# A change to a kernel

A Trainium2 kernel in raw Bass. Each change is traced through the code before it is run; then its result is given, and at the end why.

## The inputs

From the reference program:

~~~python
D_MODEL = 1024
BATCH = 1
SEQ = 1024
DEPTH = 2
DEC_BATCH = 8
DEC_SEQ = 8
PAST_LEN = 1024
PAGE_SIZE = 128
H_A = 4
DH_A = D_MODEL // 8
W_A = H_A * DH_A
CHUNK_A = 64
DH = 64
ROT_DIM = DH // 4
ROPE_THETA = 500000.0
BLK = 128
DIL_WINDOWS = (128, 512, 2048)
DIL_RATES = (1, 4, 16)
N_DIL = 3
H_B = D_MODEL // (2 * DH)
W_B = H_B * DH
H_C = D_MODEL // DH
KV_C = 2
WIN_C = 128
D_FF = 4 * D_MODEL
N_AB = (DEPTH + 1) // 2
N_C = DEPTH // 2
ALPHA = (2.0 * DEPTH) ** 0.25
BETA = (8.0 * DEPTH) ** -0.25
LN_EPS = 1e-5
IN_AB = 4 * W_A + 2 * H_A + 3 * N_DIL * W_B
OUT_AB = W_A + W_B
IN_C = (H_C + 2 * KV_C) * DH
OUT_C = H_C * DH
kernel_name = 'hybrid_mlstm_dilated_swa_decoder_step'
_drawn_inputs = setup_inputs
def setup_inputs(seed: int = 0) -> dict:
    key = jax.random.key(seed)
    ks = jax.random.split(key, 24)
    def nrm(k, shape, scale):
        return jax.random.normal(k, shape, jnp.float32) * scale
    b_gate = jnp.concatenate([nrm(ks[10], (N_AB, H_A), 0.1),
                              jnp.linspace(3.0, 6.0, H_A, dtype=jnp.float32)[None, :] + nrm(ks[11], (N_AB, H_A), 0.1)], axis=-1)
    return {
        'x_prompt': nrm(ks[0], (BATCH, SEQ, D_MODEL), 1.0),
        'x_sample': nrm(ks[1], (DEC_BATCH, DEC_SEQ, D_MODEL), 1.0),
        'state_mlstm_C': nrm(ks[2], (N_AB, DEC_BATCH, H_A, DH_A, DH_A), DH_A ** -0.5),
        'state_mlstm_n': nrm(ks[3], (N_AB, DEC_BATCH, H_A, DH_A), 0.5),
        'state_mlstm_m': nrm(ks[4], (N_AB, DEC_BATCH, H_A), 1.0),
        'cache_dil1_kv': nrm(ks[5], (N_AB, DEC_BATCH, min(DIL_WINDOWS[0], PAST_LEN), 2, H_B, DH), 1.0),
        'cache_dil2_kv': nrm(ks[6], (N_AB, DEC_BATCH, min(DIL_WINDOWS[1], PAST_LEN), 2, H_B, DH), 1.0),
        'cache_dil3_kv': nrm(ks[7], (N_AB, DEC_BATCH, min(DIL_WINDOWS[2], PAST_LEN), 2, H_B, DH), 1.0),
        'cache_swa_kv': nrm(ks[8], (N_C, DEC_BATCH, min(WIN_C, PAST_LEN), 2, KV_C, DH), 1.0),
        'w_in_ab': nrm(ks[9], (N_AB, D_MODEL, IN_AB), D_MODEL ** -0.5),
        'b_gate_ab': b_gate,
        'w_out_ab': nrm(ks[12], (N_AB, OUT_AB, D_MODEL), BETA * OUT_AB ** -0.5),
        'w_in_c': nrm(ks[13], (N_C, D_MODEL, IN_C), D_MODEL ** -0.5),
        'sinks_c': nrm(ks[14], (N_C, H_C), 0.5),
        'w_out_c': nrm(ks[15], (N_C, OUT_C, D_MODEL), BETA * OUT_C ** -0.5),
        'ln1_g': 1.0 + nrm(ks[16], (DEPTH, D_MODEL), 0.05),
        'ln1_b': nrm(ks[17], (DEPTH, D_MODEL), 0.02),
        'ln2_g': 1.0 + nrm(ks[18], (DEPTH, D_MODEL), 0.05),
        'ln2_b': nrm(ks[19], (DEPTH, D_MODEL), 0.02),
        'w_up': nrm(ks[20], (DEPTH, D_MODEL, D_FF), D_MODEL ** -0.5),
        'w_down': nrm(ks[21], (DEPTH, D_FF, D_MODEL), BETA * D_FF ** -0.5),
    }
def setup_inputs(seed=0):
    import zlib
    import numpy as np
    out = dict(_drawn_inputs(seed))
    spreads = {}
    factors = {'sinks_c': 8.0}
    for name, (base, spread) in spreads.items():
        noise = np.random.default_rng([zlib.crc32(name.encode()), seed]).standard_normal(out[name].shape)
        drawn = base * np.exp(spread * noise) if base else spread * noise
        out[name] = __import__('jax').numpy.asarray(drawn.astype(out[name].dtype))
    for name, factor in factors.items():
        out[name] = (out[name] * factor).astype(out[name].dtype)
    return out
~~~

## The kernel

This version passes the check below. Parts that the changes do not touch are left out, as marked.

~~~python
# ... lines 1 to 3 stand in the diff
from concourse import mybir
F32 = mybir.dt.float32
F32R = mybir.dt.float32r
ALU = mybir.AluOpType
ACT = mybir.ActivationFunctionType
AX = mybir.AxisListType
P = 128
D = 1024
KT = D // P
SEQ = 1024
NT = SEQ // P
BD, TD = 8, 8
NS = BD * TD
PAST = 1024
HA, DA = 4, 128
WA = HA * DA
HB, DH = 8, 64
WB = HB * DH
NG = 3
# ... lines 23 to 35 left out
def constants():
# ... lines 37 to 83 left out
    at, cols = {}, 0
    for name, a in c.items():
        at[name] = (cols, a.shape[1])
# ... lines 87 to 92 left out
    def __init__(self, sem, per=1, credit=0, pre=0):
        self.sem, self.per, self.credit, self.pre = sem, per, credit, pre
# ... lines 95 to 98 left out
class Phase:
    def __init__(self, nc, env):
        self.nc, self.env, self.stack, self.given = nc, env, ExitStack(), []
    def enter_context(self, manager):
        self.given.append(self.stack.enter_context(manager))
        return self.given[-1]
# ... lines 105 to 140 left out
        self.full_sem, self.free_sem, self.at, used = [], [], {}, {}
# ... lines 142 to 157 left out
        b, before = self.at[key]
        return self.full_sem[b], before + 1
    def free(self, *key):
        b, before = self.at[key]
        return self.free_sem[b], before + 1
    def empty(self, *key):
        b, before = self.at[key]
        return self.free_sem[b], before
@own_semaphores
def attention(nc, env, name, groups, cfg):
    H, QW, KW, swa = cfg["heads"], cfg["qw"], cfg["kw"], cfg["sinks"] is not None
    CHUNKS, SLOTS = cfg["chunks"], cfg["slots"]
    ZW = sum(w for w, _ in CHUNKS)
    COL = [sum(w for w, _ in CHUNKS[:c]) for c in range(len(CHUNKS))]
    NCH = len(CHUNKS)
# ... lines 173 to 177 left out
    TILES = NT + 1
    N = TILES * len(groups)
    HALVES = H // 8
    tiled = cfg["x_tiles"] is not None
# ... lines 182 to 197 left out
    def uses():
        for n in range(-2, N):
# ... lines 200 to 227 left out
            if attends(n):
                for b in range(HALVES):
# ... lines 230 to 241 stand in the diff
        rt_loaded = sem("rt_loaded")
        o_stored = [sem(f"o_stored{i}") for i in range(2)]
        kv_stored = [sem(f"kv_stored{i}") for i in range(6)]
        s_stored, sink_loaded = sem("s_stored"), sem("sink_loaded")
        x_hi, x_lo, w_hi, w_lo = sem("x_hi"), sem("x_lo"), sem("w_hi"), sem("w_lo")
        max_ready, exp_done, roped = (sem(nm) for nm in ("max_ready", "exp_done", "roped"))
# ... lines 248 to 273 stand in the diff
            if swa:
                own = prob[:, :, :].rearrange("p h k -> p (h k)").rearrange("p (k n) -> p k n", k=KT)
                return (*cfg["slots"], own)[c]
# ... lines 277 to 285 stand in the diff
            return src[:, halves_of_k[half], :] if tiled else src
        def x_count(n):
            return sum(16 for m in range(n % 2, n + 1, 2) if m >= given)
        def kv_parts(n):
            i, keep = n % TILES, group(n)["kv_tiles"]
# ... lines 291 to 296 left out
        with nc.Block() as block:
            @block.sync
            def _(sp):
                def load_x(n):
                    i = n % TILES
                    if tiled:
                        sp.dma_start(xn[n % 2][:, :], cfg["x_tiles"][n // TILES, i]).then_inc(x_loaded[n % 2], 16)
                        return
# ... lines 305 to 314 stand in the diff
                    g, i = group(n), n % TILES
# ... lines 316 to 319 left out
                def store_o(n):
                    g, i = group(n), n % TILES
# ... lines 322 to 328 left out
                if swa:
                    sp.dma_start(sinkb[:, :], cfg["sinks"].to_broadcast([P, H])).then_inc(sink_loaded, 16)
                if swa:
                    for ready in cfg["x_stored"]:
                        sp.wait_ge(*ready)
# ... lines 334 to 348 stand in the diff
                    if attends(n - 1):
                        for b in range(HALVES):
                            sp.wait_ge(*banks.free(n - 1, "o" if swa else "back", b))
                        store_o(n - 1)
                    if (n + 1) % TILES == NT and n + 2 < N:
                        sp.wait_ge(*lo_count((n + 2) // TILES, 0, 1))
                        cfg["load_chunk"](sp, (n + 2) // TILES, 2, staged((n + 2) // TILES, 2))
# ... lines 356 to 370 left out
                    if follow and n == 2:
                        for c in range(2):
                            sp.wait_ge(*lo_count(0, c, 1))
                        for u in range(4):
                            follow["load_w"](sp, u)
                    if n + 1 < N:
# ... lines 377 to 382 left out
                        if i == 1 and g + 1 < len(groups):
                            load_rope(g + 1)
                            for c in range(2):
                                sp.wait_ge(*lo_count(g, 1 + c, 1))
                                cfg["load_chunk"](sp, g + 1, c, staged(g + 1, c))
                        if i == 1 and g + 1 == len(groups) and cfg["prefetch"]:
                            for c in range(NCH):
                                sp.wait_ge(*lo_count(g, c, 1))
# ... lines 391 to 403 left out
            def _(pe):
# ... lines 405 to 442 left out
                        transposes([oT[0][:, 4 * b + u, :] for u in range(4)], P, n, "back", b)
# ... lines 444 to 459 stand in the diff
                            passes = sample_passes(xT[n % 2][0][:, k, :], hi, lo, k == KT - 1)
                        for q, (xp, wp, w) in enumerate(passes):
                            last = pe.matmul(bank(n, "z", c)[0:w, 0:CHUNKS[c][0]], xp, wp,
# ... lines 463 to 519 left out
            def _(act):
                def evacuate(dst, cols, *key):
                    act.wait_ge(*banks.full(*key))
                    nc.scalar.copy(dst, bank(*key)[:, 0:cols]).then_inc(banks.free(*key)[0], 1)
                def x_out(n):
                    rows = rows_of(n)
                    if tiled:
                        act.wait_ge(x_loaded[n % 2], x_count(n))
                        if n >= 2:
                            act.wait_ge(*banks.full(n - 2, "z", NCH - 1))
                    for half in range(2):
                        if not tiled:
                            act.wait_ge(*banks.full(n, "x", half))
                        nc.scalar.copy(xT[n % 2][0][:, halves_of_k[half], 0:rows], raw_x(n, half)[:, :, 0:rows]).then_inc(x_hi, 1)
                def round_weights(g, c):
                    act.wait_ge(cfg["w_sems"][g][c], 16)
# ... lines 536 to 542 stand in the diff
                        if h % 4 == 0:
                            act.wait_ge(max_ready, index(n) * (H // 4) + h // 4 + 1)
                        e = nc.scalar.activation(prob[:, h, 0:w], prob[:, h, 0:w], ACT.Exp, bias=nmx[:, h:h + 1], scale=SCALE,
                                                 accum_out=o[:, MX + H + h:MX + H + h + 1])
                        if h % 2 and not swa:
                            e.then_inc(exp_done, 1)
# ... lines 549 to 556 stand in the diff
                        x_out(1)
                for n in range(-1, N):
                    if attends(n):
                        exponentials(n)
                    if n + 1 < N and (n + 1) % TILES == NT and n + 2 < N:
                        for c in range(2):
                            round_weights((n + 2) // TILES, c)
# ... lines 564 to 567 left out
                    if follow and n == NT - 1:
                        act.wait_ge(*banks.full(NT, "z", NCH - 1))
# ... lines 570 to 587 left out
            def _(dve):
# ... lines 589 to 591 left out
                    ins.then_inc(dve_step, 1)
                    dve.wait_ge(dve_step, steps[0])
# ... lines 594 to 608 stand in the diff
                    dve.wait_ge(*banks.full(n, "z", c))
                    at = 0
                    for kind, a, w in CHUNKS[c][1]:
# ... lines 612 to 614 left out
                        if n >= back and not attends(n - back):
                            dve.wait_ge(s_stored, 32 * ((n - back) // TILES + 1))
# ... lines 617 to 646 left out
                def maxima(n, part):
                    w, o = P * spans(n), osb[index(n) % 2]
                    mask = cst(group(n)["mask"])[:, 2 * P - w:2 * P]
                    if swa and n == 0 and part == 0:
                        dve.wait_ge(*lo_count(0, 2, 1))
# ... lines 652 to 683 left out
                def scale_probs(n, part):
                    w, o, hs = P * spans(n), osb[n % 2], slice(8 * part, 8 * part + 8)
# ... lines 686 to 688 left out
                    dve.tensor_tensor(prob[:, hs, 0:w], prob[:, hs, 0:w],
                                      rden[:, hs].rearrange("p (h o) -> p h o", o=1).broadcast_to([P, 8, w]), ALU.mult).then_inc(scaled, 1)
# ... lines 691 to 698 stand in the diff
                        maxima(n, 0)
                    if attends(n - 1) and not swa:
                        o_out(n - 1)
                    if n >= 0 and n % TILES == NT and n + 1 < N:
                        rest_of_weights((n + 1) // TILES, 2)
# ... lines 704 to 737 left out
def mlstm(nc, env, cfg):
    EDGES = cfg["edges"]
    NCH, U = len(EDGES) - 1, 4
    KINDS = (("q", 0, WA), ("k", WA, 2 * WA), ("v", 2 * WA, 3 * WA), ("o", 3 * WA, 4 * WA), ("gate", 4 * WA, 4 * WA + 2 * HA))
    Q_T, K_T, G_T, C_T = 0, 1, 2, 3
    w_sems, cst = cfg["w_sems"], env["cst"]
# ... lines 744 to 748 left out
    with ExitStack() as ctx:
        def sb(nm, shape, dt=F32):
            return ctx.enter_context(nc.sbuf_tensor(f"m_{nm}", shape, dt))
        def sem(nm):
            return env["sems"].enter_context(nc.semaphore(f"m_{nm}"))
        xn = [sb(f"xn{i}", [P, D]) for i in range(2)]
# ... lines 755 to 769 left out
        cols = sb("cols", [P, P])
# ... lines 771 to 773 left out
        kw = sb("kw", [P, HA, P])
# ... lines 775 to 781 left out
        W_AT = [EDGES[c + 1] - EDGES[c] for c in range(NCH)]
        late = ExitStack()
        def sb_late(nm, shape):
            return late.enter_context(nc.sbuf_tensor(f"m_{nm}", shape, F32))
# ... lines 786 to 802 left out
        with ExitStack() as first:
            w_raw = [first.enter_context(nc.sbuf_tensor(f"m_w{c}_raw", [P, KT, W_AT[c]], F32)) for c in range(3)] + cfg["raw"]
# ... lines 805 to 810 left out
        w_hi, w_lo, x_hi, x_lo = sem("w_hi"), sem("w_lo"), Count(sem("x_hi"), 2), Count(sem("x_lo"), 2)
        z_full, z_free = Count(sem("z_full"), NCH), Count(sem("z_free"), NCH, credit=2)
        abs_ready, log_ready, z_ready = (Count(sem(s)) for s in ("abs_ready", "log_ready", "z_ready"))
        rows_ready, d_full, s_full = (Count(sem(s)) for s in ("rows_ready", "d_full", "s_full"))
        cols_ready, masked, w_ready, sw_ready = (Count(sem(s)) for s in ("cols_ready", "masked", "w_ready", "sw_ready"))
# ... lines 816 to 821 stand in the diff
        loaded, m0_loaded, s_cleared = sem("s_loaded"), sem("s_m0_loaded"), sem("s_cleared")
# ... lines 823 to 828 left out
        def ps(nm):
            return ctx.enter_context(nc.psum_tensor(f"m_{nm}", [P, 512], F32))
# ... lines 831 to 842 left out
        def raw_x(par, half, rows=P):
# ... lines 844 to 850 left out
        halves_of_k = [slice(0, KT // 2), slice(KT // 2, KT)]
        with nc.Block() as block:
            @block.sync
            def _(sp):
                later_tiles = cfg["x"][1:NT + 1].rearrange("(i two) p c -> two i p c", two=2)
                def load(par, tile):
                    sp.dma_start(xn[par][:, :], tile).then_inc(x_loaded[par], 16)
                sp.dma_start(biasb[:, :], cfg["bias"].to_broadcast([P, 2 * HA])).then_inc(bias_loaded, 16)
                load(0, cfg["x"][0])
                for half, ks in enumerate(halves_of_k):
                    cfg["load_first"](sp, ks, w_raw[0][:, ks, :], first_half if half == 0 else w_sems[0])
# ... lines 862 to 870 left out
                def load_state():
                    sp.wait_ge(z_full.sem, z_full.done(NT, NCH - 1))
# ... lines 873 to 879 stand in the diff
                        load(par ^ 1, later_tiles[par, i + 1])
                    elif par == 1:
# ... lines 882 to 884 left out
                sp.wait_ge(x_lo.sem, x_lo.done(0, 1))
# ... lines 886 to 914 left out
            def _(pe):
                def project(n, par, chunks):
                    for c in chunks:
                        pe.wait_ge(z_free.sem, z_free.done(n, c, back=2))
                        for k in range(KT):
                            if isinstance(n, int) and n == 0 and k % (KT // 2) == 0:
                                pe.wait_ge(w_lo, 2 * c + k // (KT // 2) + 1)
                            hi, lo = w_high[c][:, k, :], w_low[c][:, k, :]
# ... lines 923 to 930 left out
                def sample_transposes():
                    pe.wait_ge(z_free.sem, z_free.done(NT, NCH - 1))
# ... lines 933 to 1037 left out
            def _(act):
# ... lines 1039 to 1041 left out
                def x_out(i, par, rows=P):
                    act.wait_ge(x_loaded[par], 16 * (i + 1))
                    for half in range(2):
                        nc.scalar.copy(xT_hi[par][:, 4 * half:4 * half + 4, 0:rows], raw_x(par, half, rows)).then_inc(x_hi.sem, 1)
                def round_weights(c):
                    for half, ks in enumerate(halves_of_k):
                        act.wait_ge(first_half if c == half == 0 else w_sems[c], 16)
                        nc.scalar.copy(w_high[c][:, ks, :], w_raw[c][:, ks, :]).then_inc(w_hi, 1)
# ... lines 1050 to 1061 left out
                def step(i, par, n):
# ... lines 1063 to 1066 left out
                    nc.scalar.copy(frow[:, :], tbank(par, G_T)[32:32 + HA, 0:P]).then_inc(t_free.sem, 1)
# ... lines 1068 to 1071 left out
                    nc.scalar.copy(cols[:, :], tbank(par, C_T)[:, 0:P]).then_inc(t_free.sem, 1)
# ... lines 1073 to 1085 left out
                    nc.scalar.copy(num_in[:, HA - 1, :], wide(ps_o, 1, HA - 1)).then_inc(num_copied.sem, 1)
# ... lines 1087 to 1108 left out
                nc.scalar.copy(s_cols[:, :], ps_t[1][:, 0:P]).then_inc(cols_out, 1)
# ... lines 1110 to 1116 left out
                for hh in range(2):
                    mine = slice(hh * NS, (hh + 1) * NS)
# ... lines 1119 to 1124 stand in the diff
                nc.scalar.copy(nout[:, :], ps_d[0:BD * HA, 0:P]).then_inc(nT_out, 1)
            @block.gpsimd
            def _(pool):
# ... lines 1128 to 1147 left out
                pool.wait_ge(z_full.sem, z_full.done(NT, NCH - 1))
# ... lines 1149 to 1154 left out
                pool.memset(qz[:, :, :, :], 0.0).then_inc(s_cleared, 1)
                pool.wait_ge(s_cleared, 1)
# ... lines 1157 to 1162 stand in the diff
                def link(ins):
                    steps[0] += 1
# ... lines 1165 to 1170 left out
                def z_out(n, par, chunks):
                    for c in chunks:
                        dve.wait_ge(z_full.sem, z_full.done(n, c))
                        src, lo = zbank(par, c), EDGES[c]
                        sample = isinstance(n, int) and n == NT
                        held = NS if sample else P
                        for kind, a, b in KINDS:
# ... lines 1178 to 1183 left out
                            elif kind == "v":
                                heads = slice((a - V0) // DA, (b - V0) // DA)
# ... lines 1186 to 1206 left out
                def x_rest(n, par, sample=False):
                    for half in range(2):
                        ks = slice(4 * half, 4 * half + 4)
                        dve.wait_ge(x_hi.sem, x_hi.done(n, half))
                        held = NS if sample else P
                        dst = xT_hi[par][:, ks, NS:2 * NS] if sample else xT_lo[par][:, ks, :]
                        dve.tensor_tensor(dst, raw_x(par, half, held), xT_hi[par][:, ks, 0:held].bitcast(F32), ALU.subtract).then_inc(x_lo.sem, 1)
                def rest_of_weights(c):
                    for half, ks in enumerate(halves_of_k):
                        dve.wait_ge(w_hi, 2 * c + half + 1)
                        dve.tensor_tensor(w_low[c][:, ks, :], w_raw[c][:, ks, :], w_high[c][:, ks, :].bitcast(F32), ALU.subtract).then_inc(w_lo, 1)
                def gates(n, par):
                    dve.wait_ge(z_free.sem, z_free.done(n, NCH - 1))
# ... lines 1220 to 1379 left out
    for half in range(2):
# ... lines 1381 to 1402 left out
def window_sample_and_projection(nc, env, cfg, prior_psum, prior):
# ... lines 1404 to 1431 left out
    with ExitStack() as ctx:
        def sb(nm, shape, dt=F32):
            return ctx.enter_context(nc.sbuf_tensor(f"wp_{nm}", shape, dt))
        def sem(nm):
            return env["sems"].enter_context(nc.semaphore(f"wp_{nm}"))
# ... lines 1437 to 1453 left out
        mT = [[sb(f"mT{i}_{x}", [P, KT, P], F32R) for x in ("hi", "lo")] for i in range(2)]
        wo = [sb(f"wo_{x}", [P, KT, D], F32R) for x in ("hi", "lo")]
# ... lines 1456 to 1478 left out
        ob_stored, m_hi, m_lo, w_hi, w_lo = (sem(x) for x in ("ob_stored", "m_hi", "m_lo", "w_hi", "w_lo"))
# ... lines 1480 to 1484 left out
        def ahead(n):
            return n - (NTT - X_AHEAD)
        def staged(u):
            return (mlp_tiles["unit3"][:, :] if u == 3 else W[:, u * 2048:(u + 1) * 2048]).rearrange("p (k n) -> p k n", n=512)
# ... lines 1489 to 1502 left out
        def rest_of_weights(dve, u):
            dve.wait_ge(w_hi, u + 1)
            dve.tensor_tensor(w_unit(wo[1], u), staged(u), w_unit(wo[0], u).bitcast(F32), ALU.subtract).then_inc(w_lo, 1)
# ... lines 1506 to 1525 left out
                def load_x(n):
                    sp.dma_start(acc[n][0:rows_of(n), :], cfg["x"][n * P:n * P + rows_of(n), :]).then_inc(x_loaded[n % 2], 16)
# ... lines 1528 to 1542 left out
                        cfg["prefetch"](mlp_tiles)(sp)
# ... lines 1544 to 1789 left out
        return dict(load_w=load_w, load_mix=load_mix, load_samples=load_samples, weights=weights, rest_of_weights=rest_of_weights,
                    mix_out=mix_out, mix_rest=mix_rest, emit=emit)
@own_semaphores
def sample_and_projection(nc, env, cfg):
# ... lines 1794 to 1796 left out
    BLOCKS = ((0,), (1, 2, 3, 4), (5, 6, 7, 8))
    COL = {0: 8, 1: 0, 2: 1, 3: 2, 4: 3, 5: 4, 6: 5, 7: 6, 8: 7}
# ... lines 1799 to 1821 left out
    with ExitStack() as ctx:
        def sb(nm, shape, dt=F32):
            return ctx.enter_context(nc.sbuf_tensor(f"sp_{nm}", shape, dt))
        def ps(nm):
            return ctx.enter_context(nc.psum_tensor(f"sp_{nm}", [P, 512], F32))
        def sem(nm):
            return env["sems"].enter_context(nc.semaphore(f"sp_{nm}"))
# ... lines 1829 to 1856 left out
        mT = [sb(f"mT_{x}", [P, KT, P], F32R) for x in ("hi", "lo")]
        wo = [sb(f"wo_{x}", [P, KT, D], F32R) for x in ("hi", "lo")]
# ... lines 1859 to 1871 left out
        w_hi, w_lo, q_ready, max_ready, e_done, m_hi = (
            sem(nm) for nm in ("w_hi", "w_lo", "q_ready", "max_ready", "e_done", "m_hi"))
# ... lines 1874 to 1881 left out
        with nc.Block() as block:
# ... lines 1883 to 1901 left out
                def load_x(n):
                    src = cfg["x"][n * P:(n + 1) * P, :] if n < NT else cfg["xs"]
                    sp.dma_start(xt[0:rows_of(n), :], src).then_inc(x_loaded, 16)
# ... lines 1905 to 1971 left out
            def _(pe):
# ... lines 1973 to 1999 left out
                def project(n, c):
# ... lines 2001 to 2003 left out
                    for c in (c,):
# ... lines 2005 to 2008 left out
                        for k in range(KT):
                            hi, low = (w[:, k, c * 512:(c + 1) * 512] for w in wo)
# ... lines 2011 to 2094 left out
                act.wait_ge(cfg["w_sem"], 16)
# ... lines 2096 to 2136 left out
            def _(dve):
# ... lines 2138 to 2189 left out
                def mix_rest(n):
                    rows = rows_of(n)
                    for half in range(2):
                        dve.wait_ge(m_hi, 2 * n + half + 1)
                        ks = slice(4 * half, 4 * half + 4)
# ... lines 2195 to 2209 left out
                def rest_of_weights(c):
                    cs = slice(c * 512, (c + 1) * 512)
                    dve.wait_ge(w_hi, c + 1)
                    dve.tensor_tensor(wo[1][:, :, cs], cfg["w"][:, :, cs], wo[0][:, :, cs].bitcast(F32), ALU.subtract).then_inc(w_lo, 1)
# ... lines 2214 to 2221 left out
                for n in range(NTT + 2):
# ... lines 2223 to 2254 left out
                    if n == NTT:
                        ff["x_rest"](dve, 3)
# ... lines 2257 to 2260 left out
            ff["emit"](block)
NTOK = SEQ + NS
# ... lines 2263 to 2268 stand in the diff
FT = FG // P
X_AHEAD = 4
def mlp_tensors(nc, name, sb_of, order):
    shapes = {"acc8": ([P, D], F32), "eps": ([P, 1], F32), "stage": ([P, 4 * D], F32), "unit3": ([P, 2 * D], F32)}
    for x in ("hi", "lo"):
        shapes[f"up_{x}"], shapes[f"dn_{x}"] = ([P, KT, FG], F32R), ([P, FT, D], F32R)
        for c, (_, w) in enumerate(TOK_CHUNKS):
# ... lines 2276 to 2284 left out
    return {nm: sb_of.enter_context(nc.sbuf_tensor(f"{name}_{nm}", *shapes[nm]))
            for key in order for nm in (small if key == "small" else [key])}
def mlp(nc, env, name, cfg, tiles):
# ... lines 2288 to 2293 left out
    def sem(nm):
        return env["sems"].enter_context(nc.semaphore(f"{name}_{nm}"))
    up_flat, dn_flat_raw = cfg["up_raw"], cfg["dn_raw"]
    up_raw, dn_raw = up_flat.rearrange("p (k n) -> p k n", n=FG), dn_flat_raw.rearrange("p (f n) -> p f n", f=FT)
    up, dn = ([tiles[f"{w}_{x}"] for x in ("hi", "lo")] for w in ("up", "dn"))
    xT = [[tiles[f"xT{c}_{x}"] for x in ("hi", "lo")] for c in range(len(TOK_CHUNKS))]
    acc = cfg["acc"] + ([tiles["acc8"][:, :]] if len(cfg["acc"]) == NT else [])
    hT = [[tiles[f"hT{i}_{x}"] for x in ("hi", "lo")] for i in range(2)]
# ... lines 2302 to 2309 left out
    ahead = cfg["ahead"]
# ... lines 2311 to 2313 left out
    def load_x(sp, n):
        sp.dma_start(acc[n][0:rows_of(n), :], cfg["x"][n * P:n * P + rows_of(n), :]).then_inc(x_loaded[n], 16)
# ... lines 2316 to 2339 left out
        for half in range(2):
# ... lines 2341 to 2346 left out
    def x_out(act, n):
        for half in range(2):
            act.wait_ge(t_full, 2 * n + half + 1)
            nc.scalar.copy(x_part(0, half, n), ps_d[2 * (n % 2) + half][:, :].rearrange("p (k t) -> p k t", t=P)[:, :, 0:rows_of(n)])\
                .then_inc(t_free, 1)
    def x_rest(dve, n):
        for half in range(2):
            dve.wait_ge(t_free, 2 * n + half + 1)
            dve.tensor_tensor(x_part(1, half, n), ps_d[2 * (n % 2) + half][:, :].rearrange("p (k t) -> p k t", t=P)[:, :, 0:rows_of(n)],
                              as32(x_part(0, half, n)), ALU.subtract).then_inc(x_split, 1)
# ... lines 2357 to 2369 left out
    def emit(block):
# ... lines 2371 to 2398 left out
        def _(pe):
            def hidden_unit(n, b):
                f, (t0, w) = unit(b)
                pe.wait_ge(relu_done.sem, relu_done.done(n, b, back=3))
                x_hi, x_lo = xT[b // FT]
# ... lines 2404 to 2412 left out
            def down_part(n, par, b, weights, starts, stops):
                m, c = ORDER[b // 2], b % 2
                bank = ps_d[(n % 2 * DN + b) % 4 if isinstance(n, int) else (par * DN + b) % 4]
                for f in range(FT):
                    hi, lo = (w[:, f * D + c * 512:f * D + (c + 1) * 512] for w in weights)
# ... lines 2418 to 2546 left out
        def _(dve):
# ... lines 2548 to 2620 left out
            dve.tensor_tensor(last_dn[1], last_dn_raw, as32(last_dn[0]), ALU.subtract).then_inc(last_lo, 1)
# ... lines 2622 to 2632 left out
    return dict(load_x=load_x, x_transposes=x_transposes, x_out=x_out, x_rest=x_rest, first_up_high=first_up_high, first_up_low=first_up_low, emit=emit)
def program(nc, a, o):
    with ExitStack() as ctx:
        def dram(nm, shape):
            return nc.dram_tensor(nm, shape, F32, kind="Internal").ap()
        def sem(nm):
            return ctx.enter_context(nc.semaphore(nm))
        consts = ctx.enter_context(nc.sbuf_tensor("consts", [P, RESIDENT], F32))
        front = ctx.enter_context(ExitStack())
        m_edges = (0, 3 * P, 6 * P, 10 * P, 13 * P, 4 * WA + 2 * HA)
        with ExitStack() as early:
            m_raw = [early.enter_context(nc.sbuf_tensor(f"m_w{c}_raw", [P, KT, m_edges[c + 1] - m_edges[c]], F32)) for c in (3, 4)]
        with ExitStack() as early:
# ... lines 2646 to 2651 stand in the diff
        og = [dram(f"og{g}", (SEQ, SROW)) for g in range(NG)]
        zs = dram("zs", (NS, 3 * NG * WB))
        mix = dram("mix", (SEQ + NS, D))
# ... lines 2655 to 2660 left out
        w_sems = {}
        def load_chunk(eng, dst, c, name, ranges, src):
            if name not in w_sems:
                w_sems[name] = [sem(f"w_{name}{i}") for i in range(len(ranges))]
            c0, width = ranges[c]
            eng.dma_start(dst, src.rearrange("(k p) n -> p k n", p=P)[:, :, c0:c0 + width]).then_inc(w_sems[name][c], 16)
        def load_staged(eng, slots, chunks, name, ranges, src):
            for c in chunks:
                load_chunk(eng, slots[:, :, c % 2 * 512:c % 2 * 512 + ranges[c][1]], c, name, ranges, src)
        def load_group(eng, g, chunks):
            load_staged(eng, w_group, chunks, f"g{g}", group_ranges(g), w_in)
        def load_m(eng, c, dst):
            load_chunk(eng, dst, c, "m", m_ranges, w_in)
        def load_m_first(eng, ks, dst, loaded):
            c0, width = m_ranges[0]
# ... lines 2676 to 2681 stand in the diff
        w_sems["m"] = [sem(f"w_m{c}") for c in range(len(m_ranges))]
        mlstm(nc, env, dict(
# ... lines 2684 to 2691 stand in the diff
            out_rows = out_p.rearrange("s two h d -> s two (h d)")
            def kv_rows(i, par, which):
# ... lines 2694 to 2714 left out
            return dict(rate=rate, mask="m_pair" if rate == 16 else "m_dil", rope=a["rope"][g], out=og[g], kv_tiles=("last", "odd", "all")[g],
                        kv_rows=kv_rows, spread=spread, store_sample=store_sample, copy_sample=copy_sample)
        wo_sem0 = sem("wo_loaded0")
        def prefetch_wo0(sp):
            sp.dma_start(w_group[:, :, :], a["w_out_ab"][0].rearrange("(k p) n -> p k n", p=P)).then_inc(wo_sem0, 16)
        attention(nc, env, "g", [dilated(g) for g in range(NG)], dict(
            heads=HB, qw=WB, kw=WB, sinks=None, x_tiles=a["xT"], w=w_group, w_sems=[w_sems[f"g{g}"] for g in range(NG)], out_norm=False,
            chunks=[(WB, [("qk", 0, WB)]), (WB, [("qk", WB, WB)]), (WB, [("v", 0, WB)])], slots=[0, 512], x_given=(), prefetch=prefetch_wo0, follow=None,
            load_chunk=lambda sp, g, c, dst: load_chunk(sp, dst, c, f"g{g}", group_ranges(g), w_in)))
        x_mid = [dram(f"x_mid{i}", (SEQ + NS, D)) for i in range(2)]
        zs_c = dram("zs_c", (NS, (HC + 2 * KVC) * DH))
        mixT_c = dram("mixT_c", (NT, P, D))
        mix_c = dram("mix_c", (NS, D))
# ... lines 2728 to 2745 left out
        def windowed():
# ... lines 2747 to 2759 left out
            attention(nc, env, "c", [dict(
                rate=1, mask="m_swa", rope=a["rope"][0], out=mixT_c, kv_tiles="last",
                kv_rows=lambda i, par, which: [out_p[:, which, :]], spread=spread, store_sample=store_sample, copy_sample=copy_sample)],
                dict(heads=HC, qw=HC * DH, kw=KVC * DH, sinks=a["sinks_c"][0:1, :], x_tiles=None, x=x_mid[1][0:SEQ, :],
                     xs=x_mid[1][SEQ:SEQ + NS, :], w_sems=[w_sems["c"]], out_norm=True, x_given=[w_group[:, n, :] for n in range(2)],
                     chunks=[(2 * KVC * DH, [("qk", HC * DH, KVC * DH), ("v", 0, KVC * DH)]), (512, [("qk", 0, 512)]), (512, [("qk", 512, 512)])],
                     slots=c_slots, prefetch=None, follow=projection, x_stored=[(f_sems[0][2], 16 * 5), (f_sems[0][3], 16 * 4)],
                     load_chunk=lambda sp, g, c, dst: load_chunk(sp, dst, c, "c", c_ranges, a["w_in_c"][0])))
        c_ranges = [(HC * DH, 2 * KVC * DH), (0, 512), (512, 512)]
        w_sems["c"] = [sem(f"w_c{c}") for c in range(len(c_ranges))]
# ... lines 2770 to 2774 left out
        sample_and_projection(nc, env, dict(
# ... lines 2776 to 2779 left out
            caches=[a[f"cache_dil{g + 1}_kv"][0] for g in range(NG)], zs=zs, mix=mix, og=og, w=w_group, w_sem=wo_sem0, x=xp, xs=xs,
            out=x_mid[0], g=a["ln1_g"][0:1, :], b=a["ln1_b"][0:1, :]))
        key_stack.close()
        def second_mlp(tiles, psum, x_ready, bank2_free):
            return feed_forward(1, tiles, acc=[w_group[:, n, :] for n in range(NT)], up_raw=tiles["stage"][:, 0:2 * D],
                                dn_raw=tiles["stage"][:, 2 * D:4 * D], psum=psum, ahead=X_AHEAD, x_ready=x_ready, bank2_free=bank2_free,
                                prefetch=lambda sp: None)
# ... lines 2787 to 2832 left out
~~~

## The check

Each version is built for the chip and then run in the instruction-level simulator with its race detector on. The run must end, and the outputs must be finite and agree with the reference within bounds. A version can fail by a data race, a semaphore race, a deadlock, NaN or inf, wrong values, a read of memory that it has not written, or a refusal by the build. The simulator fills memory that was never written with NaN and refuses most reads of bytes that still belong to an earlier tile. The race detector takes semaphore waits and drains, with what follows from them, as order. Queue order serves between TensorE's matmuls and transposes, except in the row-tile case below; on another engine it does not order a compute instruction's write after an earlier compute instruction's read, whatever the distance. It also counts as data races, when nothing orders them, two engines on one PSUM bank and 32-partition quadrant, reads included; two matmuls from different row tiles of one tiling mode into one bank and quadrant; and two Pool instructions in which different Q7 cores both read or both write the same 16 partitions, the cores being counted from each operand's start partition. A wait on an engine's compute instruction covers its earlier compute instructions. Most reads of SBUF or PSUM bytes last written under another tensor's name are refused, padding included.

## Change 1, to the kernel above

~~~diff
--- before.py
+++ after.py
@@ -1,3 +1,4 @@
+import math
 from contextlib import ExitStack
 import numpy as np
 import concourse.bass as bass
@@ -230,12 +231,15 @@
                     yield (n, "o", b), "c"
     with ExitStack() as ctx:
         def sb(nm, shape, dt=F32):
+            taken[0] += 4 * math.prod(shape[1:])
             return ctx.enter_context(nc.sbuf_tensor(f"{name}_{nm}", shape, dt))
         def ps(nm):
             return ctx.enter_context(nc.psum_tensor(f"{name}_{nm}", [P, 512], F32))
         def sem(nm):
             return env["sems"].enter_context(nc.semaphore(f"{name}_{nm}"))
-        given = len(cfg["x_given"])
+        taken = [0]
+        given_first = 1 if tiled else 0
+        given = given_first or len(cfg["x_given"])
         psum = [ps(f"ps_{'aaaabbcc'[b]}{b}") for b in range(8)]
         banks = Banks(sem, {"a": 4, "b": 2, "c": 2}, uses())
         x_loaded = [sem(f"x_loaded{i}") for i in range(2)]
@@ -248,26 +252,39 @@
         sk_ready, sink_done, dve_step, scaled = sem("sk_ready"), sem("sink_done"), sem("dve_step"), sem("scaled")
         follow = cfg["follow"](psum, banks) if cfg["follow"] else None
         xT = [[sb(f"xT{i}_{x}", [P, KT, P], F32R) for x in ("hi", "lo")] for i in range(2)]
+        if tiled:
+            xn = [sb(f"xn{i}", [P, D])[:, :] for i in range(2)]
         prob = sb("prob", [P, H, 2 * P])
         qk = [sb(f"qk{i}", [P, QW + KX]) for i in range(2)]
         v = [sb(f"v{i}", [P, KW]) for i in range(3)]
         kT = [sb(f"kT{i}", [P, UT, P]) for i in range(2)]
         if swa:
             sb("gap", [P, 97])
-        w_parts = [sb(f"w_{x}", [P, KT, ZW], F32R) for x in ("hi", "lo")]
+        w_all = [sb(f"w_{x}", [P, KT, ZW - given_first * CHUNKS[0][0]], F32R) for x in ("hi", "lo")]
         halves_of_k = [slice(0, KT // 2), slice(KT // 2, KT)]
         pT = sb("pT", [P, 2 * H, P])
         oT = [sb(f"oT{i}", [P, PAIRS, P]) for i in range(2 if swa else 1)]
         MX = 0 if swa else H * DH
         osb = [sb(f"o{i}", [P, MX + 2 * H]) for i in range(2)]
         qT = sb("qT", [P, QT, P])
-        xn = [t[:, :] for t in cfg["x_given"]] or [sb(f"xn{i}", [P, D])[:, :] for i in range(2)]
+        if not tiled:
+            xn = [t[:, :] for t in cfg["x_given"]]
         rt = [sb(f"rt{i}", [P, NT, 32]) for i in range(min(2, len(groups)))]
         rt_s = sb("rt_s", [P, 32])
         nmx = sb("nmx", [P, H])
         rot = sb("rot", [P, 2 * NROPE * 16])
         if swa:
             sinkb, sink8, sk, rden = (sb(nm, [P, H]) for nm in ("sinkb", "sink8", "sk", "rden"))
+        if tiled:
+            sb("gap", [P, (FIRST_PARTS - taken[0]) // 4])
+            w_first = [sb(f"w0_{x}", [P, KT, CHUNKS[0][0]], F32R) for x in ("hi", "lo")]
+        def w_part(x, c):
+            if given_first and c == 0:
+                return w_first[x]
+            at = COL[c] - given_first * CHUNKS[0][0]
+            return w_all[x][:, :, at:at + CHUNKS[c][0]]
+        def made(g, c):
+            return given_first and g == 0 and c == 0
         def bank(*key):
             return psum[banks.at[key][0]]
         def staged(g, c):
@@ -277,9 +294,9 @@
             at = SLOTS[(g * NCH + c) % len(SLOTS)]
             return cfg["w"][:, :, at:at + CHUNKS[c][0]]
         def hi_count(g, c, half):
-            return 2 * (g * NCH + c) + half + 1
+            return 2 * (g * NCH + c - given_first) + half + 1
         def lo_count(g, c, half):
-            return w_lo, 2 * (NCH * g + c) + half + 1
+            return w_lo, 2 * (NCH * g + c - given_first) + half + 1
         def raw_x(n, half):
             src = xn[n % 2] if tiled else bank(n, "x", half)
             src = src.rearrange("p (k t) -> p k t", t=P)
@@ -305,10 +322,10 @@
                     src = cfg["x"][i * P:(i + 1) * P, :] if i < NT else cfg["xs"]
                     sp.dma_start(xn[n % 2][0:rows_of(n), :], src).then_inc(x_loaded[n % 2], 16)
                 def x_used(n):
-                    if tiled:
-                        sp.wait_ge(x_lo, 2 * n + 2)
-                    else:
+                    if not tiled:
                         sp.wait_ge(*banks.full(n, "x", 1))
+                    elif n >= given_first:
+                        sp.wait_ge(x_lo, 2 * (n - given_first) + 2)
                 def load_rope(g):
                     sp.dma_start(rt[g % 2][:, :, :], groups[g]["rope"].rearrange("n p c -> p n c")).then_inc(rt_loaded, 16)
                 def store_kv(n):
@@ -334,15 +351,12 @@
                     for c in (1, 2):
                         cfg["load_chunk"](sp, 0, c, staged(0, c))
                 else:
-                    load_x(0)
+                    cfg["load_chunk"](sp, 0, 2, staged(0, 2))
                 load_rope(0)
                 sp.dma_start(rt_s[0:NS, :], cst("rope_s", DRAM=True)[0:NS, :]).then_inc(rt_loaded, 16)
                 if not swa:
                     load_x(1)
                 env["sems"].clear_spent(sp)
-                if not swa:
-                    sp.wait_ge(*lo_count(0, 0, 1))
-                    cfg["load_chunk"](sp, 0, 2, staged(0, 2))
                 x_used(0)
                 load_x(2)
                 for n in range(-1, N):
@@ -444,16 +458,15 @@
                 def project(n, c):
                     rows = rows_of(n)
                     if c == 0:
-                        if tiled:
-                            pe.wait_ge(x_lo, 2 * n + 2)
+                        if tiled and n >= given_first:
+                            pe.wait_ge(x_lo, 2 * (n - given_first) + 2)
                         for half in () if tiled else range(2):
                             pe.wait_ge(*banks.free(n, "x", half))
                     begin(n, "z", c)
-                    cols = slice(COL[c], COL[c] + CHUNKS[c][0])
                     for k in range(KT):
-                        if n % TILES == 0 and k % (KT // 2) == 0:
+                        if n % TILES == 0 and k % (KT // 2) == 0 and not made(n // TILES, c):
                             pe.wait_ge(*lo_count(n // TILES, c, k // (KT // 2)))
-                        hi, lo = (w[:, k, cols] for w in w_parts)
+                        hi, lo = (w_part(x, c)[:, k, :] for x in range(2))
                         if rows == P:
                             passes = [(*xw, P) for xw in split_passes((xT[n % 2][0][:, k, :], hi), (xT[n % 2][1][:, k, :], lo))]
                         else:
@@ -536,7 +549,7 @@
                     if g:
                         act.wait_ge(*banks.full(g * TILES - 1, "z", c))
                     for ks in halves_of_k:
-                        nc.scalar.copy(w_parts[0][:, ks, COL[c]:COL[c] + CHUNKS[c][0]], staged(g, c)[:, ks, :]).then_inc(w_hi, 1)
+                        nc.scalar.copy(w_part(0, c)[:, ks, :], staged(g, c)[:, ks, :]).then_inc(w_hi, 1)
                 def exponentials(n):
                     w, o = P * spans(n), osb[index(n) % 2]
                     for h in range(H):
@@ -549,8 +562,9 @@
                         if swa and h % 8 == 7:
                             act.wait_ge(sk_ready, 2 * n + h // 8 + 1)
                             nc.scalar.activation(sk[:, h - 7:h + 1], sk[:, h - 7:h + 1], ACT.Exp).then_inc(sink_done, 1)
-                round_weights(0, 0)
-                x_out(0)
+                if not tiled:
+                    round_weights(0, 0)
+                    x_out(0)
                 for c in range(1, NCH):
                     round_weights(0, c)
                     if swa and c == 1:
@@ -594,15 +608,14 @@
                 def x_rest(n):
                     rows = rows_of(n)
                     for half, ks in enumerate(halves_of_k):
-                        dve.wait_ge(x_hi, 2 * n + half + 1)
+                        dve.wait_ge(x_hi, 2 * (n - given_first) + half + 1)
                         dst = xT[n % 2][1][:, ks, :] if rows == P else xT[n % 2][0][:, ks, NS:2 * NS]
                         last = dve.tensor_tensor(dst, raw_x(n, half)[:, :, 0:rows], xT[n % 2][0][:, ks, 0:rows].bitcast(F32), ALU.subtract)
                         last.then_inc(x_lo if tiled else banks.free(n, "x", half)[0], 1)
                 def rest_of_weights(g, c):
-                    cols = slice(COL[c], COL[c] + CHUNKS[c][0])
                     for half, ks in enumerate(halves_of_k):
                         dve.wait_ge(w_hi, hi_count(g, c, half))
-                        dve.tensor_tensor(w_parts[1][:, ks, cols], staged(g, c)[:, ks, :], w_parts[0][:, ks, cols].bitcast(F32),
+                        dve.tensor_tensor(w_part(1, c)[:, ks, :], staged(g, c)[:, ks, :], w_part(0, c)[:, ks, :].bitcast(F32),
                                           ALU.subtract).then_inc(w_lo, 1)
                 def z_out(n, c):
                     rows = rows_of(n)
@@ -691,8 +704,9 @@
                 if swa:
                     dve.wait_ge(sink_loaded, 16)
                     dve.tensor_scalar(sink8[:, :], sinkb[:, :], 1.0 / SCALE, None, ALU.mult)
-                rest_of_weights(0, 0)
-                x_rest(0)
+                if not tiled:
+                    rest_of_weights(0, 0)
+                    x_rest(0)
                 rest_of_weights(0, 1)
                 for n in range(-1, N):
                     if attends(n):
@@ -816,6 +830,8 @@
         kw_ready, sig_ready, all_full, num_copied = (Count(sem(s)) for s in ("kw_ready", "sig_ready", "all_full", "num_copied"))
         ga_ready = Count(sem("ga_ready"))
         first_half = sem("first_half")
+        next_x, next_hi = sem("next_x"), sem("next_hi")
+        ahead = cfg["ahead"]
         state_ready = Count(sem("state_ready"), 1, credit=1)
         exp_gate = Count(sem("exp_gate"))
         dve_step = sem("dve_step")
@@ -873,7 +889,7 @@
                     for k in range(4):
                         sp.dma_start(C0[:, 2 * k:2 * k + 2, :, :].rearrange("p b h e -> p (b h) e"),
                                      cfg["C0"][2 * k:2 * k + 2].rearrange("b h d e -> d (b h) e")).then_inc(loaded, 16)
-                    cfg["prefetch"](sp)
+                    cfg["prefetch"](sp, next_x)
                 def step(i, par, n, more):
                     if more:
                         sp.wait_ge(x_lo.sem, x_lo.done(n + 1, 1))
@@ -1119,6 +1135,11 @@
                     nc.scalar.activation(ecol_2[mine, 0:2], s_cols[mine, 96 + hh:96 + HA:2], ACT.Exp)
                     last = nc.scalar.activation(ecol_2[mine, 2:4], s_cols[mine, 64 + hh:64 + HA:2], ACT.Exp, scale=-1.0)
                 last.then_inc(ecol_out, 1)
+                act.wait_ge(ahead["w_sem"], 16)
+                for ks in halves_of_k:
+                    nc.scalar.copy(ahead["w"][0][:, ks, :], ahead["w_raw"][:, ks, :]).then_inc(next_hi, 1)
+                act.wait_ge(next_x, 16)
+                nc.scalar.copy(ahead["x"][0][:, :, :].rearrange("p k t -> p (k t)"), ahead["x_raw"][:, :]).then_inc(next_hi, 1)
                 act.wait_ge(nq_full, 1)
                 nc.scalar.copy(s_num_in[:, :, :].rearrange("p u e -> p (u e)"), ps_o[:, 0:2 * P]).then_inc(num_out, 1)
                 act.wait_ge(nT_full, 1)
@@ -1157,6 +1178,12 @@
                 pool.wait_ge(ecol_out, 1)
                 pool.tensor_tensor(s_kw[:, :, :], z[0][0:NS, WA:2 * WA].rearrange("p (h d) -> p h d", d=P),
                                    ecol_k[:, :].rearrange("p (h o) -> p h o", o=1).broadcast_to([NS, HA, P]), ALU.mult).then_inc(kw_out, 1)
+                for half, ks in enumerate(halves_of_k):
+                    pool.wait_ge(next_hi, half + 1)
+                    pool.tensor_tensor(ahead["w"][1][:, ks, :], ahead["w_raw"][:, ks, :], ahead["w"][0][:, ks, :].bitcast(F32), ALU.subtract)
+                pool.wait_ge(next_hi, 3)
+                pool.tensor_tensor(ahead["x"][1][:, :, :].rearrange("p k t -> p (k t)"), ahead["x_raw"][:, :],
+                                  ahead["x"][0][:, :, :].rearrange("p k t -> p (k t)").bitcast(F32), ALU.subtract)
             @block.vector
             def _(dve):
                 steps, base, s_steps = [0], [0], [0]
@@ -2263,6 +2290,7 @@
 NPAD = (NT + 1) * P
 ORDER = (0, 1, NT) + tuple(range(2, NT))
 EARLY = 4
+FIRST_PARTS = 135 * 1024
 TOK_CHUNKS = [(0, 384), (384, 384), (768, 320)]
 FG = 256
 NFG = FF // FG
@@ -2646,6 +2674,14 @@
             m_low = [early.enter_context(nc.sbuf_tensor(f"m_w{c}_lo", [P, KT, m_edges[c + 1] - m_edges[c]], F32R)) for c in (3, 4)]
             m_xT_lo = early.enter_context(nc.sbuf_tensor("m_xT1_lo", [P, KT, P], F32R))
         w_group = front.enter_context(nc.sbuf_tensor("w_group", [P, KT, 2 * WB], F32))
+        with ExitStack() as early:
+            g_x = [early.enter_context(nc.sbuf_tensor(f"g_first_x_{x}", [P, KT, P], F32R)) for x in ("hi", "lo")]
+            for x in ("hi", "lo"):
+                early.enter_context(nc.sbuf_tensor(f"g_second_x_{x}", [P, KT, P], F32R))
+            g_x_raw = early.enter_context(nc.sbuf_tensor("g_first_x", [P, D], F32))
+        with ExitStack() as early:
+            early.enter_context(nc.sbuf_tensor("g_in_front", [P, FIRST_PARTS // 4], F32))
+            g_w0 = [early.enter_context(nc.sbuf_tensor(f"g_first_w_{x}", [P, KT, WB], F32R)) for x in ("hi", "lo")]
         def cst(nm, DRAM=False):
             c0, w = CONST_AT[nm]
             return (a["const"] if DRAM else consts)[:, c0:c0 + w]
@@ -2676,6 +2712,10 @@
             eng.dma_start(dst, w_in.rearrange("(k p) n -> p k n", p=P)[:, ks, c0:c0 + width]).then_inc(loaded, 16)
         def group_ranges(g):
             return [(QB0 + j * NG * WB + g * WB, WB) for j in range(3)]
+        def prefetch_first(sp, x_sem):
+            load_group(sp, 0, (0,))
+            sp.dma_start(g_x_raw[:, :], a["xT"][0, 0]).then_inc(x_sem, 16)
+            load_group(sp, 0, (1,))
         m_ranges = [(a, b - a) for a, b in zip(m_edges, m_edges[1:])]
         for g in range(NG):
             w_sems[f"g{g}"] = [sem(f"w_g{g}_{c}") for c in range(3)]
@@ -2684,8 +2724,9 @@
             x=a["xT"][0], raw=m_raw, low=m_low, xT_lo=m_xT_lo, edges=m_edges, w_sems=w_sems["m"], bias=a["b_gate_ab"][0:1, :], out=mix,
             C_p=o[2][0, 0], C_s=o[3][0], n_p=o[4][0, 0], n_s=o[5][0], m_p=o[6][0, 0], m_s=o[7][0],
             C0=a["state_mlstm_C"][0], n0=a["state_mlstm_n"][0], m0=a["state_mlstm_m"][0],
+            ahead=dict(x=g_x, x_raw=g_x_raw, w=g_w0, w_raw=w_group[:, :, 0:WB], w_sem=w_sems["g0"][0]),
             load_consts=lambda sp: sp.dma_start(consts[:, :], a["const"][:, 0:RESIDENT]).then_inc(const_loaded, 16),
-            load_weights=load_m, load_first=load_m_first, prefetch=lambda sp: load_group(sp, 0, (0, 1))))
+            load_weights=load_m, load_first=load_m_first, prefetch=prefetch_first))
         def dilated(g):
             cache_in, out_p, out_s = a[f"cache_dil{g + 1}_kv"][0], o[8 + 2 * g][0, 0], o[9 + 2 * g][0]
             keep, rate = KEEP_P[g], RATES[g]
~~~

### Trace

1. Hunks in order.
- `import math`.
- Attention's `sb` adds bytes to `taken`; `given_first` is new, is 1 when tiled, and then sets `given`.
- Attention allocations: `xn` moves behind `xT` when tiled. `w_parts` becomes `w_all`, without chunk 0 when tiled. A sized `gap` and `w_first` (names `w0_hi`, `w0_lo`) come last. `w_part` and `made` are new.
- `hi_count`, `lo_count` and `x_used` shift by `given_first`.
- SP: `load_x(0)` goes; chunk 2 of group 0 is loaded at once, with no wait.
- PE `project`: `x_lo` wait only from n = 1; weight wait skipped where `made`.
- ACT and DVE: `round_weights(0, 0)`, `x_out(0)`, `rest_of_weights(0, 0)`, `x_rest(0)` only when not tiled.
- mlstm: semaphores `next_x`, `next_hi`; the prefetch takes `next_x`; ACT makes high parts into `ahead`, Pool makes low parts.
- Program: `FIRST_PARTS`; tensors `g_first_x_*`, `g_second_x_*`, `g_first_x`, `g_in_front`, `g_first_w_*`, in two closed stacks; `prefetch_first`; `ahead=dict(...)`.

2. Are the definitions in order? `taken = [0]` follows `def sb`, but the first `sb` call is at `xT`, later. In `sb("gap", [P, (FIRST_PARTS - taken[0]) // 4])` the argument is evaluated before `sb` adds to it. `w_sems["g0"]` is filled by the `for g in range(NG)` loop before `mlstm(...)` is called. `given_first` is also set for the windowed call, where it is 0, so `given` stays 2. Names close.

3. Weight counts with NCH = 3. Group 0, chunk 1: `hi_count` gives 2*(0+1-1)+half+1 = 1, 2. ACT's first roundings are now `round_weights(0, 1)`, which bring `w_hi` to 1 and 2. Chunk 2 gives 3, 4. Group 1, chunk 0: 2*(3-1)+1 = 5, the next pair. Last, group 2 chunk 2: 2*(8-1)+2 = 16, which is eight chunks of two. The DVE's `w_lo` follows the same numbering. With `made(0, 0)` true, no `lo_count(0, 0, ...)` wait remains in `project`; that expression would give -1 or 0. The printed `lo_count(0, c, 1)` for c = 0 in `follow` belongs to the windowed call, where nothing is shifted.

4. Token-tile counts. `x_rest(1)` waits for `x_hi` >= 2*(1-1)+1 = 1 and then 2; `x_out(1)` is ACT's first, so these are its increments. `project(1, 0)` waits for `x_lo` >= 2, and `project(2, 0)` for 4. `x_count(2)` sums m in {0, 2} with m >= 1: 16, and the only load into `x_loaded[0]` by then is `load_x(2)`. For n = 1 it is 16, from `load_x(1)`. For n = 26, m runs over 2, 4, ..., 26, 13 loads, 208. The counts hold.

5. SP loads. `x_used(0)` now waits for nothing, so `load_x(2)` overwrites `xn[0]` at once. Within attention nobody reads `xn[0]` for n = 0, because `x_out(0)` and `x_rest(0)` are gone. Chunk 2 goes to `SLOTS[2 % 2] = 0`, columns 0:512 of `w_group`, which held chunk 0. Its readers were ACT's copies and Pool's subtractions in mlstm, in the earlier Block. The close therefore needs the Block's end to order the Pool tail, which carries no increment; the printed code does not show that mechanism, so this one stays as a residual risk.

6. The mlstm additions. ACT: `act.wait_ge(ahead["w_sem"], 16)`, met by `load_group(sp, 0, (0,))` with one DMA of 16. Two half copies take `next_hi` to 1, 2; then `next_x` >= 16, one DMA; the x copy takes it to 3. Pool waits for 1, 2, 3 and reads the raw and high parts; the DMA data reach it through ACT's wait. Each Pool operand is SBUF and starts at partition 0, so no cores are mixed and no PSUM is touched. Is there a cycle? SP issues the prefetch after `z_full.done(NT, NCH - 1)` and the state loads; the printed lines make it wait for nothing that ACT does after these copies. No deadlock is visible.

7. Do the `ahead` tensors lie over live mlstm buffers? `g_first_x` starts 16 KiB behind `w_group` and `g_first_w_hi` 135 KiB behind. mlstm's `sb` list is largely left out, so which buffers lie there cannot be formed. SP's start behind the last projection makes inputs and weights dead by then; no more can be said.

8. Where do the addresses land in attention? `xT0_hi`, `xT0_lo`, `xT1_hi`, `xT1_lo` are 4096 bytes each and `xn0` follows at 16 KiB: the same offsets as `g_first_x_hi`, `g_first_x_lo`, the two `g_second_x` tensors and `g_first_x`. The gap fills to 135 KiB, so `w0_hi` and `w0_lo` land on `g_first_w_hi` and `g_first_w_lo`. The design reaches the bytes by address, assuming attention allocates directly behind `w_group`.

9. Who writes those bytes under the name that reads them? Attention's `sb` builds `f"{name}_{nm}"` with name `"g"`, so the tensors are `g_xT0_hi`, `g_xT0_lo`, `g_w0_hi`, `g_w0_lo`. mlstm wrote through `ahead["x"]` and `ahead["w"]`, that is `g_first_x_hi`, `g_first_x_lo`, `g_first_w_hi`, `g_first_w_lo`. Is there a handle passed over? The attention call in `dilated` gets `w=w_group`, `x_given=()`, and no entry for `g_x` or `g_w0`; the diff adds none. Does attention write them itself first? ACT's `round_weights(0, 0)` and `x_out(0)`, and DVE's `rest_of_weights(0, 0)` and `x_rest(0)`, are behind `if not tiled:`. `x_out(2)` does write `xT[0][0]`, but it waits for `banks.full(0, "z", NCH - 1)`, after all of tile 0's projections.

10. First trip: `project(0, 0)` skips both waits and reads `hi, lo = (w_part(x, c)[:, k, :] for x in range(2))`, here `w_first`, and `xT[0][0][:, k, :]`. Both stationary and moving bytes were last written under other tensors' names. The check refuses most reads of bytes last written under another tensor's name. By contrast, `m_raw`, `m_low`, `m_xT_lo` and `w_group` are handed on as handles, so their readers use the writer's name. Matching addresses do not help here.

11. Space: attention's total shifts by at most the gap; the full limit cannot be formed because RESIDENT and KX are left out. Chunk 0's parts move rather than grow.

12. Weighing. Counts, loads and the mlstm chain close. The overlap inside mlstm and the Block-end ordering are possible risks only. The name mismatch of steps 9 and 10 is met on every schedule, at the first dilated projection. The forecast is a refused read there.

Verdict before the run: it reads memory that it has not written, or goes out of bounds (chance of passing: 9 in 100).

### Result

The version read memory that it had not written, or went out of bounds.

~~~text
RuntimeError: Attempt to read data for sbuf tensor g_xT0_hi (id: 105) accessed memory that's potentially conflicting with
  - g_first_x_hi (line 2678, 
~~~

## Trying a fix

Steps 9 and 10 found this fault: `g_xT0_hi` (id 105) reads bytes last written as `g_first_x_hi`; the message is cut after that name. The same slip awaits `w0_hi` and `w0_lo`. A repair must give attention the writer's handles, while its own allocations keep the space.

~~~diff
--- before.py
+++ after.py
@@ -254,4 +254,5 @@
         xT = [[sb(f"xT{i}_{x}", [P, KT, P], F32R) for x in ("hi", "lo")] for i in range(2)]
         if tiled:
+            xT[0] = cfg["x_first"]
             xn = [sb(f"xn{i}", [P, D])[:, :] for i in range(2)]
         prob = sb("prob", [P, H, 2 * P])
@@ -278,5 +279,7 @@
         if tiled:
             sb("gap", [P, (FIRST_PARTS - taken[0]) // 4])
-            w_first = [sb(f"w0_{x}", [P, KT, CHUNKS[0][0]], F32R) for x in ("hi", "lo")]
+            for x in ("hi", "lo"):
+                sb(f"w0_{x}", [P, KT, CHUNKS[0][0]], F32R)
+            w_first = cfg["w_first"]
         def w_part(x, c):
             if given_first and c == 0:
@@ -2760,4 +2763,5 @@
             sp.dma_start(w_group[:, :, :], a["w_out_ab"][0].rearrange("(k p) n -> p k n", p=P)).then_inc(wo_sem0, 16)
         attention(nc, env, "g", [dilated(g) for g in range(NG)], dict(
+            x_first=g_x, w_first=g_w0,
             heads=HB, qw=WB, kw=WB, sinks=None, x_tiles=a["xT"], w=w_group, w_sems=[w_sems[f"g{g}"] for g in range(NG)], out_norm=False,
             chunks=[(WB, [("qk", 0, WB)]), (WB, [("qk", WB, WB)]), (WB, [("v", 0, WB)])], slots=[0, 512], x_given=(), prefetch=prefetch_wo0, follow=None,
~~~

Every read and write of `xT[0]` and of chunk 0's parts, in all three groups, now goes through `g_x` and `g_w0`, so reader and writer share a name. The allocations and the space total stay as they were. The remaining risks are that the reserved offsets differ from those of the handles because of a left-out allocation or padding, a late mlstm write over the prepared bytes, and a race that the refused read hid. Passing is more likely than not. Chance of passing: 77 in 100.

The patched version passed the check.

The pass confirms the handles for tile 0's x and chunk 0's weights together; no run tested either hunk alone, and the patched version was not run on a chip. If the offsets coincide, as intended, the program touches the same bytes in the same order, so the patch only quiets the check. It gives up no part of the change. The equal offsets still rest on the order of the allocations, and for chunk 0's weights also on `FIRST_PARTS` and `taken`; no printed line asserts them.

## Why change 1 failed

The rule comes from the check: most reads of bytes last written under another tensor's name are refused. Before the change attention filled `xT[0]` and chunk 0's weight parts itself, with `x_out(0)`, `x_rest(0)`, `round_weights(0, 0)` and `rest_of_weights(0, 0)`, so writer and reader shared a name. If the addresses coincide, as intended, a chip would read the same bytes, so only the checker objects (not run).

The trace in hindsight. Steps 9 and 10 decided it: step 9 followed the names from writer to reader, and step 10 put the refused read in `project(0, 0)`. The weights fault that they also name is no longer in the patched version, where `w_first` is `cfg["w_first"]`; the failing run stopped before it could show it.

Recounted, the weight counts 1 to 16 and `x_count(26)` = 13 loads, 208, hold. One detail of step 9 is wrong: the attention call stands in `program`, and `dilated` only returns a group's dictionary. The call's arguments are as step 9 gives them, so its conclusion stands. Step 5's doubt about Pool's tail rested on what the Block's end orders, which the printed code does not show, and step 7's about live mlstm buffers on left-out lines. The failing run does not settle them, but the patched version keeps both places and passes the race check.

To carry over. When a change moves the production of a buffer into an earlier phase and relies on equal addresses, check that the later phase reads through the very tensor that was written, and not through a new tensor placed on the same bytes.
